# A change to a kernel

A Trainium2 kernel in Tile. Each change is traced through the code before it is run; then its result is given, and at the end why.

## The inputs

From the reference program:

~~~python
D_MODEL = 1024
BATCH = 1
SEQ = 2048
DEPTH = 1
CONV_CH = D_MODEL // 4
CONV_GROUPS = 4
CONV_WIDTH = 31
RET_VDIM = 64
RET_KDIM = RET_VDIM // 2
RET_HEADS = (3 * D_MODEL // 8) // RET_VDIM
RET_CHUNK = 128
ATT_HDIM = 64
ATT_HEADS = (3 * D_MODEL // 8) // ATT_HDIM
DILATED_BRANCHES = ((128, 1), (512, 4), (2048, 16))
ATT_BLOCK = 128
N_BUCKETS = 32
MAX_DISTANCE = 2048
D_FF = 4 * D_MODEL
EPS = 1e-6
ROPE_BASE = 10000.0
NEG_INF = -1e30
RET_W = RET_HEADS * RET_VDIM
ATT_W = ATT_HEADS * ATT_HDIM
MIX_W = CONV_CH + RET_W + ATT_W
IN_SIZES = (2 * CONV_CH, RET_HEADS * RET_KDIM, RET_HEADS * RET_KDIM, RET_W, RET_W, ATT_W, ATT_W, ATT_W)
IN_W = sum(IN_SIZES)
IN_SPLITS = [sum(IN_SIZES[:i + 1]) for i in range(len(IN_SIZES) - 1)]
kernel_name = "hybrid_conv_retention_dilated_attn"
F32 = jnp.float32
_drawn_inputs = setup_inputs
def setup_inputs(seed: int = 0) -> dict:
    key = jax.random.key(seed)
    ks = jax.random.split(key, 15)
    nrm = lambda k, shape: jax.random.normal(k, shape, F32)
    return {
        "x": nrm(ks[0], (BATCH, SEQ, D_MODEL)),
        "norm1_g": 1.0 + 0.02 * nrm(ks[1], (DEPTH, D_MODEL)),
        "w_in": nrm(ks[2], (DEPTH, D_MODEL, IN_W)) * D_MODEL ** -0.5,
        "conv_w": nrm(ks[3], (DEPTH, CONV_WIDTH, CONV_CH)) * CONV_WIDTH ** -0.5,
        "conv_b": 0.02 * nrm(ks[4], (DEPTH, CONV_CH)),
        "conv_g": 1.0 + 0.02 * nrm(ks[5], (DEPTH, CONV_CH)),
        "ret_g": 1.0 + 0.02 * nrm(ks[6], (DEPTH, RET_W)),
        "q_g": 1.0 + 0.02 * nrm(ks[7], (DEPTH, ATT_HDIM)),
        "k_g": 1.0 + 0.02 * nrm(ks[8], (DEPTH, ATT_HDIM)),
        "w_out": nrm(ks[9], (DEPTH, MIX_W, D_MODEL)) * MIX_W ** -0.5,
        "norm2_g": 1.0 + 0.02 * nrm(ks[10], (DEPTH, D_MODEL)),
        "w_ff1": nrm(ks[11], (DEPTH, D_MODEL, D_FF)) * D_MODEL ** -0.5,
        "w_ff2": nrm(ks[12], (DEPTH, D_FF, D_MODEL)) * D_FF ** -0.5,
        "rel_bias": 0.1 * nrm(ks[13], (N_BUCKETS, ATT_HEADS)),
    }
def setup_inputs(seed=0):
    import zlib
    import numpy as np
    out = dict(_drawn_inputs(seed))
    spreads = {}
    factors = {'norm1_g': 3.174,
     'conv_b': 19.315,
     'conv_g': 60.84,
     'ret_g': 7.328,
     'q_g': 8.0,
     'k_g': 8.0,
     'norm2_g': 10.65,
     'rel_bias': 23.417}
    for name, (base, spread) in spreads.items():
        noise = np.random.default_rng([zlib.crc32(name.encode()), seed]).standard_normal(out[name].shape)
        drawn = base * np.exp(spread * noise) if base else spread * noise
        out[name] = __import__('jax').numpy.asarray(drawn.astype(out[name].dtype))
    for name, factor in factors.items():
        out[name] = (out[name] * factor).astype(out[name].dtype)
    return out
~~~

## The kernel

This version passes the check below. Parts that the changes do not touch are left out, as marked.

~~~python
import math
from contextlib import ExitStack
import numpy as np
import concourse.bass as bass
from concourse import mybir
from concourse._compat import with_exitstack
F32 = mybir.dt.float32
F32R = mybir.dt.float32r
I32 = mybir.dt.int32
AF = mybir.ActivationFunctionType
ALU = mybir.AluOpType
AX = mybir.AxisListType
PSUM = bass.MemoryType.PSUM
DRAM = bass.MemoryType.DRAM
P = 128
D = 1024
KT = D // P
S = 2048
NT = S // P
FF = 4096
NF = FF // P
CONV = 256
TAPS = 31
HEADS = 6
W3 = 384
EPS = 1e-6
DILS = (1, 4, 16)
BIG = 1e30
TW = 384
HALF = 1024
GRP = 2
LEAD = 2
GAP = 2
WB = 8
LATER = 1000
CONV_A = (1, 0, 1, 0, 1)
CH = 512
@with_exitstack
def kernel_body(ctx, tc, x, xT, w_in, g1, g2, conv_w, conv_b, conv_g, ret_g, qk_g,
# ... lines 40 to 42 left out
    const = ctx.enter_context(tc.tile_pool(name="const", bufs=1))
    small = ctx.enter_context(tc.tile_pool(name="small", bufs=4))
    dram = ctx.enter_context(tc.tile_pool(name="dram", bufs=1, space=DRAM))
    qkT_d = [[dram.tile([P, 2, CH], F32, name=f"qkT_d{p}_{c}") for c in range(4)] for p in range(3)]
    v_d = dram.tile([S, W3], F32, name="v_d")
    o_d = [[dram.tile([S, 132], F32, name=f"o_d{b}_{p}") for p in range(3)] for b in range(3)]
    mix_d = [[dram.tile([P, HALF], F32, name=f"mix_d{k}_{h}") for h in range(2)] for k in range(KT)]
    band_d = dram.tile([HEADS * 3, P * TW], F32, name="band_d")
    def load_const(src, shape, name):
        t = const.tile(shape, F32, name=name)
        nc.sync.dma_start(out=t[:], in_=src)
        return t
    ident = load_const(ident_c, [P, P], "ident")
    ones = const.tile([P, 1], F32, name="ones")
# ... lines 57 to 59 left out
    rstd = const.tile([P, NT], F32, name="rstd")
    rhalf = const.tile([P, NT], F32, name="rhalf")
    power = const.tile([P, 1], F32, name="power")
    nc.vector.memset(power[:], -0.5)
    def rsqrt(y, x, n):
        nc.gpsimd.tensor_tensor(out=y, in0=x, in1=power[:].to_broadcast([P, n]), op=ALU.pow)
    def bc(ap, shape, axis):
        return ap.unsqueeze(axis).to_broadcast(shape)
    psA = ctx.enter_context(tc.tile_pool(name="psA", bufs=2, space=PSUM))
    consA = ctx.enter_context(tc.tile_pool(name="consA", bufs=1))
    stage = ctx.enter_context(tc.tile_pool(name="stage", bufs=3))
    proj = ExitStack()
    cv1 = proj.enter_context(tc.tile_pool(name="cv1", bufs=1))
    wp = proj.enter_context(tc.tile_pool(name="wp", bufs=48))
    hp = proj.enter_context(tc.tile_pool(name="hp", bufs=6))
    xp = proj.enter_context(tc.tile_pool(name="xp", bufs=2))
    first = ExitStack()
    rp = first.enter_context(tc.tile_pool(name="rp", bufs=2))
    glu = ExitStack()
    cvw = glu.enter_context(tc.tile_pool(name="cvw", bufs=16, side="right"))
    cvp = glu.enter_context(tc.tile_pool(name="cvp", bufs=2, side="right"))
    def load_a(src, shape, name, pool=consA):
        t = pool.tile(shape, F32, name=name)
        nc.sync.dma_start(out=t[:], in_=src)
        return t
    def split_weights(c0, n, pool, tag):
        hi, lo = [], []
        for k0 in range(0, KT, 2):
            raw = stage.tile([P, 2, 512], F32, tag="raw", name=f"wraw{c0}_{k0}")
            nc.sync.dma_start(out=raw[:, :, :n],
                              in_=w_in[k0 * P:(k0 + 2) * P, c0:c0 + n].rearrange("(u p) c -> p u c", p=P))
            for u in range(2):
                k = k0 + u
                a = pool.tile([P, n], F32R, tag=tag, name=f"whi{c0}_{k}")
                b = pool.tile([P, n], F32R, tag=tag, name=f"wlo{c0}_{k}")
                nc.scalar.activation(out=a[:], in_=raw[:, u, :n], func=AF.Copy, scale=g1t[:, k:k + 1])
                nc.vector.scalar_tensor_tensor(out=b[:], in0=raw[:, u, :n], scalar=g1t[:, k:k + 1],
                                               in1=a[:].bitcast(F32), op0=ALU.mult, op1=ALU.subtract)
                hi.append(a)
                lo.append(b)
        return hi, lo
    xsrc = xT.rearrange("(k p) t -> p k t", p=P)
    def load_x(i):
        xs = xp.tile([P, KT, P], F32, tag="xs", name="xs")
        nc.sync.dma_start(out=xs[:], in_=xsrc[:, :, P * i:P * (i + 1)])
        return xs
    def load_xn(i):
        xn = cvp.tile([P, D], F32, tag="xn", name="xn", bufs=1)
        nc.sync.dma_start(out=xn[:], in_=x[i * P:(i + 1) * P, :])
        return xn
    def split_x(xs):
        hh = hp.tile([P, KT, P], F32R, tag="h", name="hh")
        hl = hp.tile([P, KT, P], F32R, tag="h", name="hl")
        nc.scalar.activation(out=hh[:], in_=xs[:], func=AF.Copy)
        nc.vector.tensor_tensor(out=hl[:], in0=xs[:], in1=hh[:].bitcast(F32), op=ALU.subtract)
        return hh, hl
    def gemm(ps, hs, ws):
        hh, hl = hs
        wh, wl = ws
        for k in range(KT):
            for m, (a, b) in enumerate(((hh, wh), (hh, wl), (hl, wh))):
                nc.tensor.matmul(ps, a[:, k, :], b[k][:], start=(k == 0 and m == 0), stop=(k == KT - 1 and m == 2))
    def bias_bands():
        rb = cv1.tile([33, HEADS], F32, name="rb")
        nc.vector.memset(rb[:], 1.0)
        nc.sync.dma_start(out=rb[0:32, :], in_=rel_bias)
        for b in range(3):
            bands = rp.tile([33, TW], F32, tag="rqk", name="bands")
            nc.sync.dma_start(out=bands[:], in_=bands_c[:, b, :])
            for h in range(HEADS):
                pb = psA.tile([P, 512], F32, tag="pt", name="pb")
                nc.tensor.matmul(pb[:, :TW], rb[:, h:h + 1].to_broadcast([33, P]), bands[:],
                                 start=True, stop=True)
                bt = rp.tile([P, TW], F32, tag="rtmp", name="bt")
                nc.scalar.activation(out=bt[:], in_=pb[:, :TW], func=AF.Copy)
                nc.sync.dma_start(out=band_d[h * 3 + b].rearrange("(q w) -> q w", w=TW), in_=bt[:])
    x_first = [load_x(0)]
    w_conv = split_weights(0, 2 * CONV, cvw, "cw")
    xn_first = [load_xn(0)]
    x_first.append(load_x(1))
    xn_first.append(load_xn(1))
    w_ret = [split_weights(512 + g * W3, W3, wp, "w") for g in range(3)]
    bias_bands()
    cwt = load_a(conv_w, [P, 2, TAPS], "cwt", cv1)
    cbt = load_a(conv_b, [P, 2], "cbt", cv1)
    cgh = load_a(conv_g, [P, 2], "cgh", cv1)
    nc.vector.tensor_scalar(out=cgh[:], in0=cgh[:], scalar1=0.5, scalar2=None, op0=ALU.mult)
    grp = load_a(groups_c[:, 0:2], [P, 2], "grp", cv1)
    cbufs = []
    gq = load_a(qk_g[0], [P, 64], "gq")
    gk = load_a(qk_g[1], [P, 64], "gk")
    nc.vector.scalar_tensor_tensor(out=gq[:], in0=gq[:], scalar=-0.125, in1=gk[:],
                                   op0=ALU.mult, op1=ALU.mult)
    decay = load_a(decay_c, [P, 4, HEADS], "decay")
# ... lines 154 to 156 left out
    st8 = consA.tile([P, 2, 64], F32, name="st8")
    nc.vector.memset(st8[:], 0.0)
    def conv_chunk(c):
        cbuf = cbufs[c]
        accs = [cv1.tile([P, CH], F32, tag=f"acc{j}", name=f"acc{j}")[:] for j in range(2)]
        for w in range(TAPS):
            for j in range(2):
                src = cbuf[:, j, w:w + CH]
                if w == 0:
                    nc.vector.tensor_scalar(out=accs[j], in0=src, scalar1=cwt[:, j, 0:1],
                                            scalar2=cbt[:, j:j + 1], op0=ALU.mult, op1=ALU.add)
                else:
                    nc.vector.scalar_tensor_tensor(out=accs[j], in0=src, scalar=cwt[:, j, w:w + 1],
                                                   in1=accs[j], op0=ALU.mult, op1=ALU.add)
            if w % 3 == 2:
                yield
        for _ in range(2):
            yield
        pm = psA.tile([P, 512], F32, tag="o", name="pm")
        for j in range(2):
            sq = cv1.tile([P, CH], F32, tag="tc", name="sqc")[:]
            nc.scalar.activation(out=sq, in_=accs[j], func=AF.Square)
            for q in range(4):
                nc.tensor.matmul(pm[:, (j * 4 + q) * 2:(j * 4 + q) * 2 + 2], sq[:, q * P:(q + 1) * P],
                                 grp[:], start=True, stop=True)
        ms = small.tile([P, 16], F32, tag="msc", name="msc", bufs=2)
        nc.vector.tensor_scalar(out=ms[:], in0=pm[:, 0:16], scalar1=EPS, scalar2=None, op0=ALU.add)
        rc = small.tile([P, 16], F32, tag="rc", name="rc", bufs=2)
        rsqrt(rc[:], ms[:], 16)
        for _ in range(2):
            yield
        for j in range(2):
            pr = psA.tile([P, 512], F32, tag="pt", name="pr")
            for q in range(4):
                for g in range(2):
                    cc = (j * 4 + q) * 2 + g
                    nc.tensor.matmul(pr[g * 64:(g + 1) * 64, q * P:(q + 1) * P],
                                     rc[:, cc:cc + 1].to_broadcast([P, 64]), ident[:],
                                     start=True, stop=True)
            hn = accs[j]
            nc.vector.scalar_tensor_tensor(out=hn, in0=accs[j], scalar=cgh[:, j:j + 1], in1=pr[:],
                                           op0=ALU.mult, op1=ALU.mult)
            th = cv1.tile([P, CH], F32, tag="tc", name="thc")[:]
            nc.scalar.activation(out=th, in_=hn, func=AF.Tanh)
            nc.vector.scalar_tensor_tensor(out=th, in0=th, scalar=1.0, in1=hn,
                                           op0=ALU.add, op1=ALU.mult)
            nc.sync.dma_start(out=mix_d[j][c // 2][:, (c % 2) * CH:(c % 2 + 1) * CH], in_=th)
        yield
    def conv_part(i):
        xs = x_first[i] if i < 2 else load_x(i)
        hs = split_x(xs)
        xn = xn_first[i] if i < 2 else load_xn(i)
        ms = small.tile([P, 1], F32, tag="ms1", name="ms")
        nc.scalar.activation(out=xn[:], in_=xn[:], func=AF.Square, accum_out=ms[:])
        nc.vector.tensor_scalar(out=ms[:], in0=ms[:], scalar1=1.0 / D, scalar2=EPS, op0=ALU.mult, op1=ALU.add)
        rsqrt(rstd[:, i:i + 1], ms[:], 1)
        nc.vector.tensor_scalar(out=rhalf[:, i:i + 1], in0=rstd[:, i:i + 1], scalar1=0.5, scalar2=None,
                                op0=ALU.mult)
        ps = psA.tile([P, 512], F32, tag="mm", name="ps")
        gemm(ps[:], hs, w_conv)
        aa = cvp.tile([P, CONV], F32, tag="aa", name="aa")
        nc.scalar.activation(out=aa[:], in_=ps[:, 0:CONV], func=AF.Copy, scale=rhalf[:, i:i + 1])
        th = cvp.tile([P, CONV], F32, tag="th", name="th")
        nc.scalar.activation(out=th[:], in_=ps[:, CONV:2 * CONV], func=AF.Tanh, scale=rhalf[:, i:i + 1])
        nc.vector.scalar_tensor_tensor(out=aa[:], in0=th[:], scalar=1.0, in1=aa[:],
                                       op0=ALU.add, op1=ALU.mult)
        pt = psA.tile([P, 512], F32, tag="pt", name="ptc")
        for j in range(2):
            nc.tensor.transpose(pt[:, j * P:(j + 1) * P], aa[:, j * P:(j + 1) * P], ident[:])
        if i % 4 == 0:
            cbuf = cv1.tile([P, 2, TAPS - 1 + CH], F32, tag="cbuf", name="cbuf", bufs=2)
            if i == 0:
                nc.vector.memset(cbuf[:, :, 0:TAPS - 1], 0.0)
            else:
                nc.gpsimd.tensor_copy(out=cbuf[:, :, 0:TAPS - 1], in_=cbufs[-1][:, :, CH:CH + TAPS - 1])
            cbufs.append(cbuf)
        t0 = TAPS - 1 + (i % 4) * P
        nc.scalar.activation(out=cbufs[-1][:, :, t0:t0 + P],
                             in_=pt[:, 0:2 * P].rearrange("p (j t) -> p j t", j=2), func=AF.Copy)
        return hs
    def retain(i, hs):
        rs = rstd[:, i:i + 1]
        rt = rp.tile([P, 2, 2, 32], F32, tag="rt", name="rt")
        nc.sync.dma_start(out=rt[:], in_=rope_c[i * P:(i + 1) * P])
        ps = psA.tile([P, 512], F32, tag="mm", name="ps")
        gemm(ps[:, :W3], hs, w_ret[0])
        raw = rp.tile([P, W3], F32, tag="raw", name="rraw", bufs=1)
        nc.scalar.activation(out=raw[:], in_=ps[:, :W3], func=AF.Copy, scale=rs)
        qk = rp.tile([P, W3], F32, tag="rqk", name="rqk")
        tmp = rp.tile([P, W3], F32, tag="rtmp", name="rtmp")
        r4 = raw[:].rearrange("p (s h d) -> p s h d", s=2, h=HEADS)
        q4 = qk[:].rearrange("p (s h d) -> p s h d", s=2, h=HEADS)
        t4 = tmp[:].rearrange("p (s h d) -> p s h d", s=2, h=HEADS)
        nc.vector.tensor_tensor(out=q4, in0=r4, in1=bc(rt[:, 0], [P, 2, HEADS, 32], 2), op=ALU.mult)
        for s in range(2):
            for e in range(2):
                nc.vector.tensor_tensor(out=t4[:, s, :, e::2], in0=r4[:, s, :, 1 - e::2],
                                        in1=bc(rt[:, 1, s, e::2], [P, HEADS, 16], 1), op=ALU.mult)
        nc.vector.tensor_tensor(out=qk[:], in0=qk[:], in1=tmp[:], op=ALU.add)
        yield
        ps = psA.tile([P, 512], F32, tag="mm", name="ps")
        gemm(ps[:, :W3], hs, w_ret[1])
        vv = rp.tile([P, W3], F32, tag="rv", name="rv")
        v3 = vv[:].rearrange("p (h d) -> p h d", h=HEADS)
# ... lines 261 to 263 left out
        ps = psA.tile([P, 512], F32, tag="mm", name="ps")
        gemm(ps[:, :W3], hs, w_ret[2])
        sg = rp.tile([P, W3], F32, tag="rg", name="rg")
        th = rp.tile([P, W3], F32, tag="rtmp", name="rth")
        nc.scalar.activation(out=sg[:], in_=ps[:, :W3], func=AF.Copy, scale=rhalf[:, i:i + 1])
        nc.scalar.activation(out=th[:], in_=ps[:, :W3], func=AF.Tanh, scale=rhalf[:, i:i + 1])
        nc.vector.scalar_tensor_tensor(out=sg[:], in0=th[:], scalar=1.0, in1=sg[:], op0=ALU.add, op1=ALU.mult)
        nc.gpsimd.tensor_tensor(out=sg[:], in0=sg[:], in1=retg[:], op=ALU.mult)
        yield
        pt = psA.tile([P, 512], F32, tag="pt", name="ptr")
        for s in range(2):
            nc.tensor.transpose(pt[:, s * P:(s + 1) * P], qk[:, s * 192:s * 192 + P], ident[:])
            nc.tensor.transpose(pt[0:64, (2 + s) * P:(3 + s) * P], qk[:, s * 192 + P:s * 192 + 192], ident[:])
        kT = rp.tile([P, 2, P], F32, tag="rkT", name="rkT", bufs=1)
        nc.scalar.activation(out=kT[:, 0, :], in_=pt[:, P:2 * P], func=AF.Copy)
        nc.scalar.activation(out=kT[0:64, 1, :], in_=pt[0:64, 3 * P:4 * P], func=AF.Copy)
        qm = rp.tile([P, HEADS, P], F32, tag="rqm", name="rqm", bufs=1)
        for h in range(HEADS):
            n, c = (P, 0) if h < 4 else (64, 2 * P)
            nc.scalar.activation(out=qm[0:n, h, :], in_=pt[0:n, c:c + P], func=AF.Copy,
                                 scale=blocks4[0:n, h % 4:h % 4 + 1])
        sm = rp.tile([P, HEADS, P], F32, tag="rsm", name="rsm", bufs=1)
        for a, (h0, h1, n) in enumerate(((0, 4, P), (4, 6, 64))):
            sp = psA.tile([P, 512], F32, tag="s", name="rsp")
            w = (h1 - h0) * P
            nc.tensor.matmul(sp[:, :w], kT[0:n, a, :], qm[0:n, h0:h1, :], start=True, stop=True)
            nc.vector.tensor_tensor(out=sm[:, h0:h1, :], in0=sp[:, :w].rearrange("p (a t) -> p a t", t=P),
                                    in1=bc(causal[:], [P, h1 - h0, P], 1), op=ALU.mult)
        if i > 0:
            qT = rp.tile([P, 2, P], F32, tag="rqT", name="rqT", bufs=1)
            nc.scalar.activation(out=qT[:, 0, :], in_=pt[:, 0:P], func=AF.Copy)
            nc.scalar.activation(out=qT[0:64, 1, :], in_=pt[0:64, 2 * P:3 * P], func=AF.Copy)
            sd = rp.tile([P, HEADS, 64], F32, tag="rtmp", name="rsd")
            nc.vector.tensor_tensor(out=sd[:, 0:4, :], in0=bc(st8[:, 0, :], [P, 4, 64], 1),
                                    in1=bc(blocks4[:], [P, 4, 64], 2), op=ALU.mult)
            nc.vector.tensor_tensor(out=sd[0:64, 4:6, :], in0=bc(st8[0:64, 1, :], [64, 2, 64], 1),
                                    in1=bc(blocks4[0:64, 0:2], [64, 2, 64], 2), op=ALU.mult)
        yield
        po = psA.tile([P, 512], F32, tag="o", name="rpo")
        if i > 0:
            nc.tensor.matmul(po[:, 0:256], qT[:, 0, :], sd[:, 0:4, :], start=True, stop=False)
            nc.tensor.matmul(po[:, 256:W3], qT[0:64, 1, :], sd[0:64, 4:6, :], start=False, stop=False)
        for h in range(HEADS):
            nc.tensor.matmul(po[:, h * 64:(h + 1) * 64], sm[:, h, :], vv[:, h * 64:(h + 1) * 64],
                             start=(i == 0), stop=(i == 0 or h == HEADS - 1))
        if i < NT - 1:
            pk = psA.tile([P, 512], F32, tag="o", name="rpk")
# ... lines 311 to 315 left out
            for a in range(2):
# ... lines 317 to 319 left out
                nc.vector.tensor_scalar(out=st8[0:n, a, :], in0=st8[0:n, a, :], scalar1=decay[0:n, 3, a:a + 1],
                                        scalar2=None, op0=ALU.mult)
        sq = rp.tile([P, W3], F32, tag="rtmp", name="rsq")
        nc.scalar.activation(out=sq[:], in_=po[:, :W3], func=AF.Square)
        ss = small.tile([P, HEADS], F32, tag="rss", name="rss")
        nc.vector.tensor_reduce(out=ss[:], in_=sq[:].rearrange("p (h d) -> p h d", h=HEADS), axis=AX.X, op=ALU.add)
        nc.vector.tensor_tensor(out=ss[:], in0=ss[:], in1=decay[:, 2], op=ALU.mult)
        nc.vector.tensor_scalar(out=ss[:], in0=ss[:], scalar1=EPS, scalar2=None, op0=ALU.add)
        rr = small.tile([P, HEADS], F32, tag="rrr", name="rrr")
        rsqrt(rr[:], ss[:], HEADS)
        nc.vector.tensor_tensor(out=rr[:], in0=rr[:], in1=decay[:, 1], op=ALU.mult)
        ro = rp.tile([P, W3], F32, tag="ro", name="ro", bufs=1)
        nc.vector.tensor_tensor(out=ro[:].rearrange("p (h d) -> p h d", h=HEADS),
                                in0=po[:, :W3].rearrange("p (h d) -> p h d", h=HEADS),
                                in1=bc(rr[:], [P, HEADS, 64], 2), op=ALU.mult)
        nc.gpsimd.tensor_tensor(out=ro[:], in0=ro[:], in1=sg[:], op=ALU.mult)
        pt = psA.tile([P, 512], F32, tag="pt", name="ptr2")
        for p in range(3):
            nc.tensor.transpose(pt[:, p * P:(p + 1) * P], ro[:, p * P:(p + 1) * P], ident[:])
        rm = rp.tile([P, 3, P], F32, tag="rm", name="rm", bufs=1)
        nc.scalar.activation(out=rm[:], in_=pt[:, :W3].rearrange("p (a t) -> p a t", a=3), func=AF.Copy)
        t0 = (i % 8) * P
        for p in range(3):
            nc.sync.dma_start(out=mix_d[2 + p][i // 8][:, t0:t0 + P], in_=rm[:, p, :])
        yield
    conv_work = []
    def some_conv(n):
        at = tc.cur_priority
        tc.cur_priority = at + LATER
        while n and conv_work:
            if next(conv_work[0], "end") == "end":
                conv_work.pop(0)
            else:
                n -= 1
        tc.cur_priority = at
    hq = {}
    for i in range(NT):
        hq[i] = conv_part(i)
        if i % 4 == 3:
            conv_work.append(conv_chunk(i // 4))
        if i >= LEAD:
            for n, _ in enumerate(retain(i - LEAD, hq.pop(i - LEAD))):
                some_conv(CONV_A[n])
    glu.close()
    last = [retain(i, hq.pop(i)) for i in (NT - 2, NT - 1)]
    w_att = []
    for g in range(3):
        for t in last:
            next(t, None)
        w_att.append(split_weights(1664 + g * W3, W3, wp, "w"))
    hq = {i: split_x(load_x(i)) for i in range(2)}
    for t in last:
        for _ in t:
            some_conv(1)
    first.close()
    second = ExitStack()
    qkp = second.enter_context(tc.tile_pool(name="qkp", bufs=2, reuse_waits="tile"))
    stk = ExitStack()
    skp = stk.enter_context(tc.tile_pool(name="skp", bufs=1, side="right", reuse_waits="tile"))
    qs = [skp.tile([P, S], F32R, name=f"qs{h}") for h in range(2)]
    khi = [skp.tile([P, S], F32R, name=f"khi{h}") for h in range(2)]
    klo = [skp.tile([P, S], F32R, name=f"klo{h}") for h in range(2)]
    tabp = stk.enter_context(tc.tile_pool(name="tabp", bufs=1, side="right", reuse_waits="tile"))
    def band_table(p, b, full):
        w = 2 * P if full else P
        t = tabp.tile([P, 2, w], F32, tag=f"tab{b}", name="tab")
        for h in range(2):
            src = band_d[(2 * p + h) * 3 + b][127:127 + P * (TW - 1)].rearrange("(q w) -> q w", w=TW - 1)
            nc.sync.dma_start(out=t[:, h, :], in_=src[:, 2 * P - w:2 * P])
        return t
    def load_tables(p):
        return [band_table(p, b, b < 2) for b in range(3)]
    def build(p, c):
        cs = slice(c * CH, (c + 1) * CH)
        for h in range(2):
            raw = stage.tile([P, 2, CH], F32, tag="raw", name="qkraw")
            for u in range(2):
                nc.sync.dma_start(out=raw[u * 64:(u + 1) * 64], in_=qkT_d[p][c][h * 64:(h + 1) * 64])
            nc.scalar.activation(out=qs[h][:, cs], in_=raw[:, 0, :], func=AF.Copy)
            nc.scalar.activation(out=khi[h][:, cs], in_=raw[:, 1, :], func=AF.Copy)
            nc.gpsimd.tensor_tensor(out=qs[h][64:P, cs], in0=raw[64:P, 0, :], in1=qs[h][64:P, cs].bitcast(F32),
                                    op=ALU.subtract)
            nc.gpsimd.tensor_tensor(out=klo[h][:, cs], in0=raw[:, 1, :], in1=khi[h][:, cs].bitcast(F32),
                                    op=ALU.subtract)
    def att_part(i, hs):
        qk = []
        ss = small.tile([P, 2 * HEADS], F32, tag="ssq", name="ssq")
        for s in range(2):
            ps = psA.tile([P, 512], F32, tag="mm", name="ps")
            gemm(ps[:, :W3], hs, w_att[s])
            raw = qkp.tile([P, W3], F32, tag="raw", name="raw", bufs=4)
            nc.scalar.activation(out=raw[:], in_=ps[:, :W3], func=AF.Copy, scale=rstd[:, i:i + 1])
            sq = qkp.tile([P, W3], F32, tag="sqq", name="sqq")
            nc.scalar.activation(out=sq[:], in_=raw[:], func=AF.Square)
            nc.vector.tensor_reduce(out=ss[:, s * HEADS:(s + 1) * HEADS],
                                    in_=sq[:].rearrange("p (h d) -> p h d", h=HEADS), axis=AX.X, op=ALU.add)
            qk.append(raw)
            yield
        ps = psA.tile([P, 512], F32, tag="mm", name="ps")
        gemm(ps[:, :W3], hs, w_att[2])
        vt = qkp.tile([P, W3], F32, tag="vt", name="vt")
        nc.scalar.activation(out=vt[:], in_=ps[:, :W3], func=AF.Copy, scale=rstd[:, i:i + 1])
        nc.sync.dma_start(out=v_d[i * P:(i + 1) * P, :], in_=vt[:])
        ms = small.tile([P, 12], F32, tag="ms12", name="ms12")
        nc.vector.tensor_scalar(out=ms[:], in0=ss[:], scalar1=1.0 / 64, scalar2=EPS,
                                op0=ALU.mult, op1=ALU.add)
        rq = small.tile([P, 12], F32, tag="rq", name="rq")
        rsqrt(rq[:], ms[:], 12)
        for s in range(2):
            v3 = qk[s][:].rearrange("p (h d) -> p h d", h=HEADS)
            nc.vector.tensor_tensor(out=v3, in0=v3, in1=bc(rq[:, s * HEADS:(s + 1) * HEADS], [P, HEADS, 64], 2),
                                    op=ALU.mult)
            if s == 0:
                nc.vector.tensor_tensor(out=v3, in0=v3, in1=bc(gq[:], [P, HEADS, 64], 1), op=ALU.mult)
            pt = psA.tile([P, 512], F32, tag="pt", name="ptq")
            for p in range(3):
                nc.tensor.transpose(pt[:, p * P:(p + 1) * P], qk[s][:, p * P:(p + 1) * P], ident[:])
            tt = qkp.tile([P, 3, P], F32, tag="tt", name="tt")
            nc.scalar.activation(out=tt[:], in_=pt[:, :W3].rearrange("p (a t) -> p a t", a=3), func=AF.Copy)
            for p in range(3):
                nc.sync.dma_start(out=qkT_d[p][i // 4][:, s, (i % 4) * P:(i % 4 + 1) * P], in_=tt[:, p, :])
        yield
    pair = [att_part(i, hq.pop(i)) for i in range(2)]
    for n in range(4):
        for t in pair:
            next(t, None)
            some_conv(1)
        if n < 2:
            hq[2 + n] = split_x(load_x(2 + n))
    for i in range(2, NT):
        for n, _ in enumerate(att_part(i, hq.pop(i))):
            some_conv(1)
            if n == 0 and i + 2 < NT:
                hq[i + 2] = split_x(load_x(i + 2))
        if i % 4 == 1 and i > 4:
            build(0, i // 4 - 1)
        if i == 8:
            tabs = load_tables(0)
    some_conv(100)
    second.close()
    proj.close()
    att = ExitStack()
    lp = att.enter_context(tc.tile_pool(name="lp", bufs=4, side="right", reuse_waits="tile"))
    op = att.enter_context(tc.tile_pool(name="op", bufs=3, side="right", reuse_waits="tile"))
    cp = att.enter_context(tc.tile_pool(name="cp", bufs=2, side="right", reuse_waits="tile"))
    vp = att.enter_context(tc.tile_pool(name="vp", bufs=4, side="right", reuse_waits="tile"))
    actp = ctx.enter_context(tc.tile_pool(name="actp", bufs=16, reuse_waits="tile"))
    wcp = ctx.enter_context(tc.tile_pool(name="wcp", bufs=WB, reuse_waits="tile"))
    def split(src, pool, tag, shape):
        a = pool.tile(shape, F32R, tag=tag, name="hi_" + tag)
        b = pool.tile(shape, F32R, tag=tag, name="lo_" + tag)
        raw = stage.tile(shape, F32, tag="raw", name="rawc")
        nc.sync.dma_start(out=raw[:], in_=src)
        nc.scalar.activation(out=a[:], in_=raw[:], func=AF.Copy)
        nc.vector.tensor_tensor(out=b[:], in0=raw[:], in1=a[:].bitcast(F32), op=ALU.subtract)
        return a, b
    def load_mix(k, H):
        return split(mix_d[k][H][:], actp, "act", [P, HALF])
    def load_wout(d):
        return split(w_out[d], wcp, "w", [P, KT, P])
    turn = [0]
    def attend(tab, blocks, odst):
        orow = op.tile([P, 2, 132], F32, tag="orow", name="orow")
# ... lines 483 to 486 left out
        if one:
            sps = [psA.tile([P, 512], F32, tag=("s", "mm")[turn[0] % 2], name="sp")] * 2
            pts = [psA.tile([P, 512], F32, tag="pt", name="pt")] * 2
        else:
            sps = [psA.tile([P, 512], F32, tag=("s", "mm")[h], name="sp") for h in range(2)]
            pts = [psA.tile([P, 512], F32, tag="pt", name="pt") for _ in blocks]
# ... lines 493 to 499 left out
        for h in range(2):
            sp = sps[h]
            o = h * 256 if one else 0
            for u, (qsl, ksl, vlist) in enumerate(blocks):
                nk = len(vlist)
                c0, n = o + u * step, nk * P
                lt = lp.tile([P, 256], F32, tag="lt", name="lt", bufs=8)
# ... lines 507 to 514 left out
        po = psA.tile([P, 512], F32, tag="o", name="po")
        for u, (qsl, ksl, vlist) in enumerate(blocks):
            nk = len(vlist)
            if u == 0 or not one:
                st = lp.tile([P, 512], F32, tag="st", name="st")
# ... lines 520 to 535 left out
    def combine(p, g):
        ot = cp.tile([P, 4, 3, 132], F32, tag="ot", name="ot", bufs=1)
# ... lines 538 to 542 left out
        mn = small.tile([P, 4, 2], F32, tag="mn", name="mn")
        nc.vector.tensor_reduce(out=mn[:], in_=nm.rearrange("p n b h -> p n h b"), axis=AX.X, op=ALU.min)
        e = small.tile([P, 4, 3, 2], F32, tag="e", name="e")
# ... lines 546 to 548 left out
        se = small.tile([P, 4, 3, 2], F32, tag="se", name="se")
        for b in range(3):
            nc.vector.tensor_tensor(out=se[:, :, b, :], in0=e[:, :, b, :], in1=ot[:, :, b, 130:132], op=ALU.mult)
        den = small.tile([P, 4, 2], F32, tag="den", name="den")
# ... lines 553 to 559 left out
        mt = cp.tile([P, 4, P], F32, tag="mt", name="mt", bufs=1)
# ... lines 561 to 563 left out
        pt = psA.tile([P, 512], F32, tag="o", name="ptm")
        for n in range(4):
            nc.tensor.transpose(pt[:, n * P:(n + 1) * P], mt[:, n, :], ident[:])
        mo = cp.tile([P, 512], F32, tag="mo", name="mo", bufs=1)
# ... lines 568 to 570 left out
    def tick():
        for x in todo:
            x[0] -= 1
        due = [x for x in todo if x[0] <= 0]
        todo[:] = [x for x in todo if x[0] > 0]
        for x in due:
            x[1]()
    def add_combine(delay, p, g):
        c = combine(p, g)
        for n in range(3):
            todo.append([delay + n * GAP, lambda: next(c, None)])
    def attention(p):
# ... lines 583 to 591 left out
        def branch16(r0):
            if r0 % 4 == 0:
                v16t[0] = vp.tile([P, 4, P], F32, tag="v", name="v16")
                nc.sync.dma_start(out=v16t[0][:], in_=v16[:, r0:r0 + 4, :])
            blocks = []
            for r in (r0, r0 + 1):
                sl = slice(r, r + 16 * P - 15, 16)
                blocks.append((sl, sl, [v16t[0][:, r % 4, :]]))
            attend(tab16, blocks, o16[:, r0:r0 + 2, :])
        def branch4(half, r):
            m0 = 2 * half
            lo0 = max(m0 - 1, 0)
            vt = vp.tile([P, 4, P], F32, tag="v", name="v4")
            nc.sync.dma_start(out=vt[:, :m0 + 2 - lo0, :], in_=v4[r][:, lo0:m0 + 2, :])
            blocks = []
            for m in (m0, m0 + 1):
                lo = max(m - 1, 0)
                q0 = 512 * m + r
                blocks.append((slice(q0, q0 + 4 * P - 3, 4), slice(512 * lo + r, q0 + 4 * P - 3, 4),
                               [vt[:, mm - lo0, :] for mm in range(lo, m + 1)]))
            attend(tab4, blocks, o4[r][:, m0:m0 + 2, :])
        def branch1(n):
            n0 = max(n - 1, 0)
            vt = vp.tile([P, 4, P], F32, tag="v", name="v1")
            nc.sync.dma_start(out=vt[:, :n + 2 - n0, :], in_=v1[:, n0:n + 2, :])
            blocks = []
            for nn in (n, n + 1):
                lo = max(nn - 1, 0)
                blocks.append((slice(nn * P, (nn + 1) * P), slice(lo * P, (nn + 1) * P),
                               [vt[:, m - n0, :] for m in range(lo, nn + 1)]))
            attend(tab1, blocks, o1[:, n:n + 2, :])
# ... lines 623 to 652 left out
    def ahead(k, d):
        at = tc.cur_priority
        tc.cur_priority = at + LATER
        if k is not None:
            mix0.append(load_mix(k, 0))
        if d is not None:
            wout0.append(load_wout(d))
        tc.cur_priority = at
# ... lines 661 to 672 left out
    x1p = ctx.enter_context(tc.tile_pool(name="x1p", bufs=8, side="right", reuse_waits="tile"))
    tp = ctx.enter_context(tc.tile_pool(name="tp", bufs=2, side="right", reuse_waits="tile"))
    hidp = ctx.enter_context(tc.tile_pool(name="hidp", bufs=8, side="right", reuse_waits="tile"))
    wxp = ctx.enter_context(tc.tile_pool(name="wxp", bufs=2, side="right", reuse_waits="tile"))
    turn = [0]
    def bank(name):
        turn[0] += 1
        return psA.tile([P, CH], F32, tag=("mm", "s", "pt", "o")[turn[0] % 4], name=name)
    def mm3(ps, w, wsel, act, csel, first, last):
        for m, (a, b) in enumerate(((0, 0), (0, 1), (1, 0))):
            nc.tensor.matmul(ps, w[a][wsel], act[b][csel], start=(first and m == 0), stop=(last and m == 2))
    for H in range(2):
        mix = mix0 if H == 0 else [load_mix(k, H) for k in range(KT)]
        x1, h2 = [], []
        ssum = [tp.tile([P, CH], F32, tag="ssum", name=f"ssum{c}") for c in range(2)]
        for d in range(KT):
            wo = wout0[d] if H == 0 and d < len(wout0) else load_wout(d)
            xt = x1p.tile([P, HALF], F32, tag="x1", name=f"x1_{d}")
            nc.sync.dma_start(out=xt[:], in_=xT[d * P:(d + 1) * P, H * HALF:(H + 1) * HALF])
            for c in range(2):
# ... lines 693 to 699 left out
                else:
                    sq = tp.tile([P, CH], F32, tag="sq", name="sq2")
# ... lines 702 to 704 left out
        for k in range(KT):
            hh = actp.tile([P, HALF], F32R, tag="act", name=f"h2h{k}")
            hl = actp.tile([P, HALF], F32R, tag="act", name=f"h2l{k}")
# ... lines 708 to 711 left out
        rb = tp.tile([P, HALF], F32, tag="rb", name="rb", bufs=1)
        for c in range(2):
# ... lines 714 to 716 left out
            ms = small.tile([P, 4], F32, tag="ms4", name="ms4")
            nc.vector.tensor_scalar(out=ms[:], in0=pm[:, 0:4], scalar1=1.0 / D, scalar2=EPS,
                                    op0=ALU.mult, op1=ALU.add)
            r2 = small.tile([P, 4], F32, tag="r2", name="r2")
# ... lines 721 to 726 left out
        def ff1(g):
            hid, w2 = [], []
            for f in range(g * GRP, (g + 1) * GRP):
                w1 = split(w_ff1[f], wxp if f % GRP == 0 else wcp, "w", [P, KT, P])
                hh = hidp.tile([P, HALF], F32R, tag="hid", name="hidh")
                hl = hidp.tile([P, HALF], F32R, tag="hid", name="hidl")
                for c in range(2):
# ... lines 734 to 737 left out
                    r = tp.tile([P, CH], F32, tag="r", name="r")
# ... lines 739 to 746 left out
        def ff2(g, hid, w2):
            for d in range(KT):
                for c in range(2):
                    cs = slice(c * CH, (c + 1) * CH)
                    ps = bank("pso")
                    for u in range(GRP):
                        mm3(ps[:], w2[u], (slice(None), slice(d * P, (d + 1) * P)), hid[u], (slice(None), cs),
                            u == 0, u == GRP - 1)
                    nc.vector.tensor_tensor(out=x1[d][:, cs], in0=x1[d][:, cs], in1=ps[:], op=ALU.add)
                if g == NF // GRP - 1:
                    nc.sync.dma_start(out=outT[d * P:(d + 1) * P, H * HALF:(H + 1) * HALF], in_=x1[d][:])
# ... lines 758 to 764 left out
    ident = np.eye(P, dtype=np.float32)
# ... lines 766 to 799 left out
def _layout(x, norm1_g, w_in, conv_w, conv_b, conv_g, ret_g, q_g, k_g, w_out, norm2_g, w_ff1, w_ff2, rel_bias):
# ... lines 801 to 815 left out
    for name, v in zip(("ident_c", "bands_c", "rope_c", "decay_c", "causal_c", "groups_c"), _shape_constants()):
        a[name] = v
    return {k: np.ascontiguousarray(v) for k, v in a.items()}
def kernel(**inputs):
    import concourse.bacc as bacc
    import concourse.tile as tile
    from concourse.bass_utils import run_bass_kernel_spmd
    nc = bacc.Bacc("TRN2", target_bir_lowering=False, num_devices=1)
    arrays = _layout(**{k: np.asarray(v) for k, v in inputs.items()})
    args = [nc.dram_tensor(n, v.shape, mybir.dt.from_np(v.dtype), kind="ExternalInput").ap()
            for n, v in arrays.items()]
    out = nc.dram_tensor("outT", (D, S), F32, kind="ExternalOutput").ap()
    with tile.TileContext(nc) as tc:
        kernel_body(tc, *args, out)
    r = run_bass_kernel_spmd(nc, [arrays], core_ids=[0])
    return np.ascontiguousarray(r.results[0]["outT"].T)[None]
~~~

## The check

Each version is built for the chip and then run in the instruction-level simulator with its race detector on. The run must end, and the outputs must be finite and agree with the reference within bounds. A version can fail by a data race, a semaphore race, a deadlock, NaN or inf, wrong values, a read of memory that it has not written, or a refusal by the build. The simulator fills memory that was never written with NaN and refuses most reads of bytes that still belong to an earlier tile. Tile gives a tile its slot at its first write; tiles of one tag take their slots in the order in which the code first writes them, while other ready work may be reordered; a deadlock over slots is found when the kernel is built. The race detector takes semaphore waits and drains, with what follows from them, as order. Queue order serves between TensorE's matmuls and transposes, except in the row-tile case below; on another engine it does not order a compute instruction's write after an earlier compute instruction's read, whatever the distance. It also counts as data races, when nothing orders them, two engines on one PSUM bank and 32-partition quadrant, reads included; two matmuls from different row tiles of one tiling mode into one bank and quadrant; and two Pool instructions in which different Q7 cores both read or both write the same 16 partitions, the cores being counted from each operand's start partition. A wait on an engine's compute instruction covers its earlier compute instructions. Most reads of SBUF or PSUM bytes last written under another tensor's name are refused, padding included.

## Change 1, to the kernel above

~~~diff
--- before.py
+++ after.py
@@ -74,7 +74,7 @@
     hp = proj.enter_context(tc.tile_pool(name="hp", bufs=6))
     xp = proj.enter_context(tc.tile_pool(name="xp", bufs=2))
     first = ExitStack()
-    rp = first.enter_context(tc.tile_pool(name="rp", bufs=2))
+    rp = first.enter_context(tc.tile_pool(name="rp", bufs=2, side="right"))
     glu = ExitStack()
     cvw = glu.enter_context(tc.tile_pool(name="cvw", bufs=16, side="right"))
     cvp = glu.enter_context(tc.tile_pool(name="cvp", bufs=2, side="right"))
@@ -134,6 +134,9 @@
                 nc.scalar.activation(out=bt[:], in_=pb[:, :TW], func=AF.Copy)
                 nc.sync.dma_start(out=band_d[h * 3 + b].rearrange("(q w) -> q w", w=TW), in_=bt[:])
     x_first = [load_x(0)]
+    hq = {}
+    def prefetch(i):
+        hq[i] = split_x(x_first.pop(0) if x_first else load_x(i))
     w_conv = split_weights(0, 2 * CONV, cvw, "cw")
     xn_first = [load_xn(0)]
     x_first.append(load_x(1))
@@ -203,8 +206,7 @@
             nc.sync.dma_start(out=mix_d[j][c // 2][:, (c % 2) * CH:(c % 2 + 1) * CH], in_=th)
         yield
     def conv_part(i):
-        xs = x_first[i] if i < 2 else load_x(i)
-        hs = split_x(xs)
+        hs = hq[i]
         xn = xn_first[i] if i < 2 else load_xn(i)
         ms = small.tile([P, 1], F32, tag="ms1", name="ms")
         nc.scalar.activation(out=xn[:], in_=xn[:], func=AF.Square, accum_out=ms[:])
@@ -220,6 +222,7 @@
         nc.scalar.activation(out=th[:], in_=ps[:, CONV:2 * CONV], func=AF.Tanh, scale=rhalf[:, i:i + 1])
         nc.vector.scalar_tensor_tensor(out=aa[:], in0=th[:], scalar=1.0, in1=aa[:],
                                        op0=ALU.add, op1=ALU.mult)
+        yield
         pt = psA.tile([P, 512], F32, tag="pt", name="ptc")
         for j in range(2):
             nc.tensor.transpose(pt[:, j * P:(j + 1) * P], aa[:, j * P:(j + 1) * P], ident[:])
@@ -233,8 +236,11 @@
         t0 = TAPS - 1 + (i % 4) * P
         nc.scalar.activation(out=cbufs[-1][:, :, t0:t0 + P],
                              in_=pt[:, 0:2 * P].rearrange("p (j t) -> p j t", j=2), func=AF.Copy)
-        return hs
-    def retain(i, hs):
+        if i % 4 == 3:
+            conv_work.append(conv_chunk(i // 4))
+        yield
+    def retain(i):
+        hs = hq[i]
         rs = rstd[:, i:i + 1]
         rt = rp.tile([P, 2, 2, 32], F32, tag="rt", name="rt")
         nc.sync.dma_start(out=rt[:], in_=rope_c[i * P:(i + 1) * P])
@@ -282,6 +288,11 @@
             n, c = (P, 0) if h < 4 else (64, 2 * P)
             nc.scalar.activation(out=qm[0:n, h, :], in_=pt[0:n, c:c + P], func=AF.Copy,
                                  scale=blocks4[0:n, h % 4:h % 4 + 1])
+        if i > 0:
+            qT = rp.tile([P, 2, P], F32, tag="rqT", name="rqT", bufs=1)
+            nc.scalar.activation(out=qT[:, 0, :], in_=pt[:, 0:P], func=AF.Copy)
+            nc.scalar.activation(out=qT[0:64, 1, :], in_=pt[0:64, 2 * P:3 * P], func=AF.Copy)
+        yield
         sm = rp.tile([P, HEADS, P], F32, tag="rsm", name="rsm", bufs=1)
         for a, (h0, h1, n) in enumerate(((0, 4, P), (4, 6, 64))):
             sp = psA.tile([P, 512], F32, tag="s", name="rsp")
@@ -290,9 +301,6 @@
             nc.vector.tensor_tensor(out=sm[:, h0:h1, :], in0=sp[:, :w].rearrange("p (a t) -> p a t", t=P),
                                     in1=bc(causal[:], [P, h1 - h0, P], 1), op=ALU.mult)
         if i > 0:
-            qT = rp.tile([P, 2, P], F32, tag="rqT", name="rqT", bufs=1)
-            nc.scalar.activation(out=qT[:, 0, :], in_=pt[:, 0:P], func=AF.Copy)
-            nc.scalar.activation(out=qT[0:64, 1, :], in_=pt[0:64, 2 * P:3 * P], func=AF.Copy)
             sd = rp.tile([P, HEADS, 64], F32, tag="rtmp", name="rsd")
             nc.vector.tensor_tensor(out=sd[:, 0:4, :], in0=bc(st8[:, 0, :], [P, 4, 64], 1),
                                     in1=bc(blocks4[:], [P, 4, 64], 2), op=ALU.mult)
@@ -333,6 +341,7 @@
                                 in0=po[:, :W3].rearrange("p (h d) -> p h d", h=HEADS),
                                 in1=bc(rr[:], [P, HEADS, 64], 2), op=ALU.mult)
         nc.gpsimd.tensor_tensor(out=ro[:], in0=ro[:], in1=sg[:], op=ALU.mult)
+        yield
         pt = psA.tile([P, 512], F32, tag="pt", name="ptr2")
         for p in range(3):
             nc.tensor.transpose(pt[:, p * P:(p + 1) * P], ro[:, p * P:(p + 1) * P], ident[:])
@@ -352,28 +361,123 @@
             else:
                 n -= 1
         tc.cur_priority = at
-    hq = {}
-    for i in range(NT):
-        hq[i] = conv_part(i)
-        if i % 4 == 3:
-            conv_work.append(conv_chunk(i // 4))
-        if i >= LEAD:
-            for n, _ in enumerate(retain(i - LEAD, hq.pop(i - LEAD))):
-                some_conv(CONV_A[n])
+    conv_of = [conv_part(i) for i in range(NT)]
+    ret_of = [retain(i) for i in range(NT)]
+    def go(g, taps=0):
+        next(g, None)
+        some_conv(taps)
+    prefetch(0)
+    prefetch(1)
+    for n in range(2):
+        go(conv_of[n])
+    for g in range(3):
+        for n in range(2):
+            go(ret_of[n])
+        if g == 0:
+            for n in range(2):
+                go(conv_of[n])
+    prefetch(2)
+    for n in (0, 0, 0, 1):
+        go(ret_of[n])
+    for i in range(2, NT - 2):
+        c, r, b = conv_of[i], ret_of[i], ret_of[i - 1]
+        go(c)
+        go(b)
+        if i == 2:
+            go(ret_of[0])
+        go(r, 1)
+        go(b)
+        go(c)
+        prefetch(i + 1)
+        go(r, 1)
+        go(r)
+        go(b)
+        go(r)
+    E2, E1, E0 = ret_of[NT - 3:]
+    c1, c0 = conv_of[NT - 2:]
+    w_att = []
+    def att_weights(g):
+        w_att.append(split_weights(1664 + g * W3, W3, wp, "w"))
+    prefetch(NT - 1)
+    go(c1)
+    go(E2)
+    go(c0, 1)
+    go(E2)
+    go(c1)
+    go(E1)
+    go(c0)
+    go(E0, 1)
+    att_weights(0)
     glu.close()
-    last = [retain(i, hq.pop(i)) for i in (NT - 2, NT - 1)]
-    w_att = []
-    for g in range(3):
-        for t in last:
-            next(t, None)
-        w_att.append(split_weights(1664 + g * W3, W3, wp, "w"))
-    hq = {i: split_x(load_x(i)) for i in range(2)}
-    for t in last:
-        for _ in t:
-            some_conv(1)
-    first.close()
+    go(E2)
+    go(E1)
+    go(E0, 1)
+    att_weights(1)
+    go(E1)
+    go(E1)
+    go(E0)
+    att_weights(2)
+    go(E1)
+    go(E1)
+    go(E0)
     second = ExitStack()
     qkp = second.enter_context(tc.tile_pool(name="qkp", bufs=2, reuse_waits="tile"))
+    def att_part(i):
+        hs = hq[i]
+        qk = []
+        ss = small.tile([P, 2 * HEADS], F32, tag="ssq", name="ssq")
+        for s in range(2):
+            ps = psA.tile([P, 512], F32, tag="mm", name="ps")
+            gemm(ps[:, :W3], hs, w_att[s])
+            raw = qkp.tile([P, W3], F32, tag="raw", name="raw", bufs=4)
+            nc.scalar.activation(out=raw[:], in_=ps[:, :W3], func=AF.Copy, scale=rstd[:, i:i + 1])
+            sq = qkp.tile([P, W3], F32, tag="sqq", name="sqq")
+            nc.scalar.activation(out=sq[:], in_=raw[:], func=AF.Square)
+            nc.vector.tensor_reduce(out=ss[:, s * HEADS:(s + 1) * HEADS],
+                                    in_=sq[:].rearrange("p (h d) -> p h d", h=HEADS), axis=AX.X, op=ALU.add)
+            qk.append(raw)
+            yield
+        ms = small.tile([P, 12], F32, tag="ms12", name="ms12")
+        nc.vector.tensor_scalar(out=ms[:], in0=ss[:], scalar1=1.0 / 64, scalar2=EPS,
+                                op0=ALU.mult, op1=ALU.add)
+        rq = small.tile([P, 12], F32, tag="rq", name="rq")
+        rsqrt(rq[:], ms[:], 12)
+        for s in range(2):
+            v3 = qk[s][:].rearrange("p (h d) -> p h d", h=HEADS)
+            nc.vector.tensor_tensor(out=v3, in0=v3, in1=bc(rq[:, s * HEADS:(s + 1) * HEADS], [P, HEADS, 64], 2),
+                                    op=ALU.mult)
+            if s == 0:
+                nc.vector.tensor_tensor(out=v3, in0=v3, in1=bc(gq[:], [P, HEADS, 64], 1), op=ALU.mult)
+        ps = psA.tile([P, 512], F32, tag="mm", name="ps")
+        gemm(ps[:, :W3], hs, w_att[2])
+        vt = qkp.tile([P, W3], F32, tag="vt", name="vt")
+        nc.scalar.activation(out=vt[:], in_=ps[:, :W3], func=AF.Copy, scale=rstd[:, i:i + 1])
+        nc.sync.dma_start(out=v_d[i * P:(i + 1) * P, :], in_=vt[:])
+        yield
+        for s in range(2):
+            pt = psA.tile([P, 512], F32, tag="pt", name="ptq")
+            for p in range(3):
+                nc.tensor.transpose(pt[:, p * P:(p + 1) * P], qk[s][:, p * P:(p + 1) * P], ident[:])
+            tt = qkp.tile([P, 3, P], F32, tag="tt", name="tt")
+            nc.scalar.activation(out=tt[:], in_=pt[:, :W3].rearrange("p (a t) -> p a t", a=3), func=AF.Copy)
+            for p in range(3):
+                nc.sync.dma_start(out=qkT_d[p][i // 4][:, s, (i % 4) * P:(i % 4 + 1) * P], in_=tt[:, p, :])
+        yield
+    att_of = [att_part(i) for i in range(NT)]
+    prefetch(0)
+    prefetch(1)
+    go(att_of[0])
+    go(E0)
+    go(E1)
+    go(att_of[1])
+    go(E0)
+    prefetch(2)
+    go(att_of[0])
+    go(att_of[1], 1)
+    go(E0)
+    go(att_of[0])
+    go(att_of[1], 1)
+    first.close()
     stk = ExitStack()
     skp = stk.enter_context(tc.tile_pool(name="skp", bufs=1, side="right", reuse_waits="tile"))
     qs = [skp.tile([P, S], F32R, name=f"qs{h}") for h in range(2)]
@@ -401,60 +505,19 @@
                                     op=ALU.subtract)
             nc.gpsimd.tensor_tensor(out=klo[h][:, cs], in0=raw[:, 1, :], in1=khi[h][:, cs].bitcast(F32),
                                     op=ALU.subtract)
-    def att_part(i, hs):
-        qk = []
-        ss = small.tile([P, 2 * HEADS], F32, tag="ssq", name="ssq")
-        for s in range(2):
-            ps = psA.tile([P, 512], F32, tag="mm", name="ps")
-            gemm(ps[:, :W3], hs, w_att[s])
-            raw = qkp.tile([P, W3], F32, tag="raw", name="raw", bufs=4)
-            nc.scalar.activation(out=raw[:], in_=ps[:, :W3], func=AF.Copy, scale=rstd[:, i:i + 1])
-            sq = qkp.tile([P, W3], F32, tag="sqq", name="sqq")
-            nc.scalar.activation(out=sq[:], in_=raw[:], func=AF.Square)
-            nc.vector.tensor_reduce(out=ss[:, s * HEADS:(s + 1) * HEADS],
-                                    in_=sq[:].rearrange("p (h d) -> p h d", h=HEADS), axis=AX.X, op=ALU.add)
-            qk.append(raw)
-            yield
-        ps = psA.tile([P, 512], F32, tag="mm", name="ps")
-        gemm(ps[:, :W3], hs, w_att[2])
-        vt = qkp.tile([P, W3], F32, tag="vt", name="vt")
-        nc.scalar.activation(out=vt[:], in_=ps[:, :W3], func=AF.Copy, scale=rstd[:, i:i + 1])
-        nc.sync.dma_start(out=v_d[i * P:(i + 1) * P, :], in_=vt[:])
-        ms = small.tile([P, 12], F32, tag="ms12", name="ms12")
-        nc.vector.tensor_scalar(out=ms[:], in0=ss[:], scalar1=1.0 / 64, scalar2=EPS,
-                                op0=ALU.mult, op1=ALU.add)
-        rq = small.tile([P, 12], F32, tag="rq", name="rq")
-        rsqrt(rq[:], ms[:], 12)
-        for s in range(2):
-            v3 = qk[s][:].rearrange("p (h d) -> p h d", h=HEADS)
-            nc.vector.tensor_tensor(out=v3, in0=v3, in1=bc(rq[:, s * HEADS:(s + 1) * HEADS], [P, HEADS, 64], 2),
-                                    op=ALU.mult)
-            if s == 0:
-                nc.vector.tensor_tensor(out=v3, in0=v3, in1=bc(gq[:], [P, HEADS, 64], 1), op=ALU.mult)
-            pt = psA.tile([P, 512], F32, tag="pt", name="ptq")
-            for p in range(3):
-                nc.tensor.transpose(pt[:, p * P:(p + 1) * P], qk[s][:, p * P:(p + 1) * P], ident[:])
-            tt = qkp.tile([P, 3, P], F32, tag="tt", name="tt")
-            nc.scalar.activation(out=tt[:], in_=pt[:, :W3].rearrange("p (a t) -> p a t", a=3), func=AF.Copy)
-            for p in range(3):
-                nc.sync.dma_start(out=qkT_d[p][i // 4][:, s, (i % 4) * P:(i % 4 + 1) * P], in_=tt[:, p, :])
-        yield
-    pair = [att_part(i, hq.pop(i)) for i in range(2)]
-    for n in range(4):
-        for t in pair:
-            next(t, None)
-            some_conv(1)
-        if n < 2:
-            hq[2 + n] = split_x(load_x(2 + n))
+    go(att_of[0])
     for i in range(2, NT):
-        for n, _ in enumerate(att_part(i, hq.pop(i))):
-            some_conv(1)
-            if n == 0 and i + 2 < NT:
-                hq[i + 2] = split_x(load_x(i + 2))
+        go(att_of[i], 1)
+        go(att_of[i - 1])
+        if i + 1 < NT:
+            prefetch(i + 1)
+        go(att_of[i], 1)
+        go(att_of[i])
         if i % 4 == 1 and i > 4:
             build(0, i // 4 - 1)
         if i == 8:
             tabs = load_tables(0)
+    go(att_of[NT - 1])
     some_conv(100)
     second.close()
     proj.close()
@@ -825,7 +888,7 @@
     args = [nc.dram_tensor(n, v.shape, mybir.dt.from_np(v.dtype), kind="ExternalInput").ap()
             for n, v in arrays.items()]
     out = nc.dram_tensor("outT", (D, S), F32, kind="ExternalOutput").ap()
-    with tile.TileContext(nc) as tc:
+    with tile.TileContext(nc, schedule_with_timeline_sim=True) as tc:
         kernel_body(tc, *args, out)
     r = run_bass_kernel_spmd(nc, [arrays], core_ids=[0])
     return np.ascontiguousarray(r.results[0]["outT"].T)[None]
~~~

### Trace

1. The hunks in order.
- `rp` moves to `side="right"`.
- `hq` and `prefetch` appear early; `x_first` is now popped.
- `conv_part` takes `hq[i]`, gains a yield before `ptc`, and appends `conv_chunk` itself.
- `retain(i)` takes `hq[i]`; its `qT` copies move up; it gains yields after `qT` and before `ptr2`.
- The driver loops become hand-ordered `go` calls with fewer taps. This touches tags `h`, `w`, `cbuf`, `aa`, all of `rp`, and `pt`/`o`/`s`/`mm`.
- `att_part` moves up, with the normalisation ahead of the v gemm and the transposes in a fourth segment. `qkp` opens while `rp` is open.
- `TileContext` gets `schedule_with_timeline_sim=True`.

2. Pool stacks. The right side now holds `rp`, then `cvw` and `cvp`. `glu.close()` removes the top two, then `first.close()` removes `rp`, and only then does `skp` open. The left side gets `qkp` above `xp`, and `second.close()` comes before `proj.close()`. Both sides close last in, first out. Space: while `glu` is open, the set of pools is the old one. Later `rp` (about 25.5 KiB) and `qkp` (15 KiB) coexist without `cvw` (32 KiB) and `cvp` (8 KiB), so the sum is below the old peak.

3. Segment counts. `retain` shows yields after the `qk` add, after `sg`, after `qT`, after `sd`, before `ptr2`, and at the end. Lines 261 to 263 are left out. The old `CONV_A` has five entries indexed by `n`, and the old tail made three `next` calls per three weight groups, so the old body has five yields, one of them in the omission. The new body has seven segments:
- .1 w_ret[0], .2 w_ret[1], .3 w_ret[2]
- .4 transposes, `kT`, `qm`, `qT`
- .5 `sm`, `sd`
- .6 `po`, state, `ro`
- .7 `ptr2`, DMA

4. Does every `retain` finish? ret0 gets .1-.3 in the `g` loop, .4-.6 in `(0, 0, 0, 1)`, and .7 at `if i == 2`. ret1 gets .1-.3, .4, and then .5, .6, .7 as `b` at i=2. In trip i (say 8), `r` = ret8 gets four segments and `b` = ret7 gets three. The last trip, 13, leaves ret13 at .4. In the tail, E2 gets two calls before `glu.close()` and one after, reaching .7. E1 gets .1, .2, .3, .4, .5, .6, and .7 after `go(E0)` in the attention start. E0 gets .1, .2, .3, .4, then .5, .6, .7. `first.close()` follows the last. Nothing is dropped.

5. Does the state recurrence keep its order? `st8` is read in .5 and updated in .6. ret1.5 at i=2 follows ret0.6. Trip i runs ret(i-1).5 then .6, after the same pair of ret(i-2). E1.5 follows E2.6, and E0.5 follows E1.6. The sequence is unchanged. The printed `pk` lines are partly missing (311-315, 317-319), but they stay inside .6.

6. Single-slot `rp` tags.
- `rqT` lives .4 to .6: ret(i).4 closes trip i, after ret(i-1).6. E0.4 comes after E1.6.
- `rkT` and `rqm` live .4 to .5, and are covered by the same order.
- `rsm` lives .5 to .6.
- `ro` lives .6 to .7: ret0.7 precedes ret1.6 at i=2; E2.7 precedes E1.6; E1.7 precedes E0.6.

No one-buffer tile is requested while its predecessor's reader depends on the new one.

7. Two-slot `rp` tags. `rqk` lives .1 to .6. At trip i, ret(i).1 and ret(i-1) hold both, and ret(i-2).6 is past. `rv` and `rg` hold at most two. `rtmp`: `rsd` of ret(i-1) holds one slot across ret(i).1, whose `tmp` is transient in the other, and `rsq` then has a slot. This closes with no cycle.

8. Activations. `h` has six buffers, so three pairs. `prefetch(2)` comes after ret0.3 and ret1.3. Trip i holds pairs i and i+1. `prefetch(NT - 1)` holds 14 and 15. The attention start holds 0, 1 and 2. Is a stale `hq[i]` possible, since entries are no longer popped? Retains bind `hs` at .1, and E0.1 is long before the second `prefetch(0)`. att0 and att1 follow `prefetch(0)` and `prefetch(1)`; att2.1 follows `prefetch(2)`; att(i+1).1 follows `prefetch(i + 1)` in trip i. All are fresh. `x_first` has two entries, for prefetches 0 and 1.

9. Weights. Tag `w` holds 48 tiles, all `w_ret`. `att_weights(0)` replaces `w_ret[0]` after E0.1. `att_weights(1)` follows E1.2 and E0.2. `att_weights(2)` follows E1.3 and E0.3. Every gemm reader precedes its replacement.

10. `cbuf` has two slots, and the taps fall from three to two per trip. Is there a deadlock? `conv_chunk` yields ten times at w=2..29, and w=30 is in step 11. `pm` is in step 13 and `pr` in step 15. Chunk 0 is appended at conv3.2. The tap total is 1 after i=3 and 9 after i=7, and 10 by conv8.2, which writes the third `cbuf`. Step 11 of chunk 0, the last reader of the first `cbuf`, is written later in the code. It is Vector work on `accs` and the old `cbuf` only, so it is ready while `ptc` of i=8 waits.

11. The fourth `cbuf` at i=12 is worse: 18 taps are issued, while chunk 1's w=30 is tap 26, reached only at the second `go(att_of[1], 1)`. `ptc` 12 and 13 can hold both `pt` banks until then. Do taps 19 to 26 need `pt`? Chunk 0's `pr` is tap 15, written at i=10, ahead of `ptc` 12. Chunk 1's steps 1 to 11 need only `acc` slots, freed by chunk 0, and the second `cbuf`. Chunk 1's `pm` and `pr` are taps 28 and 30, behind the release. The wait has no cycle, as `LATER` only lowers priority. It costs time. `load_xn(1)` with `bufs=1` is already written ahead of xn0's reader, so a write ahead of an older tile's readers is legal here.

12. Other tags. `aa` crosses the new yield with two tiles at most (conv 0/1, 14/15). conv seg 2 runs in order 0..15, so `cbufs[-1]` is right. All conv segments precede `glu.close()`. PSUM tiles are all born and read within one segment, and four tags of two fill eight banks.

13. Attention. `raw` has four slots: att0 and att1 fill them, att0.4 precedes att2.1, and afterwards at most three are live. Each att gets four segments, the last through the closing `go(att_of[NT - 1])`. `build(0, 0)` at i=5 needs att3.4, written at i=4; i=9 and i=13 match likewise. `rstd` and `rhalf` columns come from conv seg 1, before their readers. In seg 3 the multiply by `gq` still precedes the transposes. Remaining conv steps: 26 + 28 = 54 of 60, finished by `some_conv(100)` before `proj.close()`.

14. The scheduler flag changes order by an estimate. Dependencies are tracked on accesses, so order cannot remove a wait. Whether the builder knows the argument cannot be read from the code.

15. Weighing up: no fault is found. The riskiest access is the fourth `cbuf` write against chunk 1's late taps. It is closed by `if w % 3 == 2: yield`, whose steps up to w=30 allocate no PSUM tile. The residue is that long slot wait together with the scheduler flag, which would surface as a deadlock at build. The forecast is a pass.

Verdict before the run: it passes the check (chance of passing: 80 in 100).

### Result

The version passed the check.

## Why change 1 passed

A near version deadlocked:

~~~text
DeadlockException: Deadlock detected!
Tile xs_715 (needed by I-716, InstDMACopy from kernel.py::104) is waiting for a slot of tag 'xs' (without tag= or offset=, a tile's tag is its name) of pool 'xp' (bufs=2); all of that tag's slots are held by xs_144, xs_188.
[cut]
~~~

From that version to this one:

~~~diff
--- before.py
+++ after.py
@@ -137,5 +137,5 @@
     hq = {}
     def prefetch(i):
-        hq[i] = split_x(x_first[i] if i < len(x_first) else load_x(i))
+        hq[i] = split_x(x_first.pop(0) if x_first else load_x(i))
     w_conv = split_weights(0, 2 * CONV, cvw, "cw")
     xn_first = [load_xn(0)]
@@ -889,5 +889,5 @@
             for n, v in arrays.items()]
     out = nc.dram_tensor("outT", (D, S), F32, kind="ExternalOutput").ap()
-    with tile.TileContext(nc) as tc:
+    with tile.TileContext(nc, schedule_with_timeline_sim=True) as tc:
         kernel_body(tc, *args, out)
     r = run_bass_kernel_spmd(nc, [arrays], core_ids=[0])
~~~

The place most exposed is tag `xs` of `xp`, which has two slots. `x_first` holds `load_x(0)` and `load_x(1)`, and `prefetch` is called for 0 and 1 twice: before the convolution and again before attention. In this version `x_first.pop(0) if x_first else load_x(i)` empties the list on the first two calls. The second `prefetch(0)` therefore loads a new tile, and the first two are released after their early splits.

The near version indexed `x_first[i]` without removing anything. Its second `prefetch(0)` and `prefetch(1)` read the first two tiles again, so both slots stayed held until attention. The message fits: `xs_715` waits while `xs_144` and `xs_188` hold all slots. Likely these are `load_x(2)` and the two first loads. The late splits cannot run early to free them: their `h` tiles follow, in first-write order, those of `prefetch(2)` through `prefetch(NT - 1)`, which need the waiting load. That closes the cycle.

The rule behind the message, beside first-write order, is that a slot is held until its tile's last access in the code, read or write. The kernel before the change was protected because `conv_part` alone used `x_first`, and the attention phase called `load_x(i)` afresh. The near version gave no program, so nothing reached a chip.

The trace in hindsight. Step 8 comes nearest to the deciding point: "`x_first` has two entries, for prefetches 0 and 1" matches the pops. It counts the six `h` buffers and asks about stale `hq` entries, but never counts the two `xs` slots or asks who reads the first loads last, so the real risk closes only in part. Recounted and holding: seven `retain` segments, 18 taps at the fourth `cbuf`, chunk 1's w=30 at tap 26, 54 of 60 steps. Step 3 infers one yield in omitted lines, and step 5 rests partly on omitted `pk` lines. The pass settles the long `cbuf` wait of step 11 and the builder doubt of step 14.

To carry over. When a change routes a second phase through a helper that can return preloaded tiles, check that each such tile is handed out once; a late second reader keeps its slot, and here the loads between the phases needed that slot.
